# A change to a kernel

A Trainium2 kernel in Tile. Each change is traced through the code before it is run; then its result is given, and at the end why.

## The inputs

From the reference program:

~~~python
D_MODEL = 1024
BATCH = 1
SEQ = 256
DEPTH = 1
N_META = 16
CONV_CH = 512
CONV_KERNEL = 31
RWKV_WIDTH = 512
RWKV_HEAD = 64
RWKV_HEADS = RWKV_WIDTH // RWKV_HEAD
RANK_W = 64
RANK_A = 64
RANK_G = 128
N_BRANCH = 2
SHIFT_TOTAL = 3 * RWKV_WIDTH + RANK_W + RANK_A + RANK_G
IN_SPLITS = [CONV_CH, 2 * CONV_CH, 2 * CONV_CH + SHIFT_TOTAL]
IN_TOTAL = 2 * CONV_CH + SHIFT_TOTAL + N_BRANCH * D_MODEL
RWKV_SPLITS = [RWKV_WIDTH, 2 * RWKV_WIDTH, 3 * RWKV_WIDTH, 3 * RWKV_WIDTH + RANK_W, 3 * RWKV_WIDTH + RANK_W + RANK_A]
PEER_HEADS = 8
PEER_NKEYS = 128
PEER_EXPERTS = PEER_NKEYS * PEER_NKEYS
PEER_DHALF = 128
PEER_TOPK = 16
TOK_BLOCK = 256
RMS_EPS = 1e-6
LN_EPS = 1e-5
GN_EPS = 64e-5
DEPTH_2 = 2
N_MEM = 256
GLA_HEADS = 6
GLA_DK = 64
GLA_DV = 128
GLA_K = GLA_HEADS * GLA_DK
GLA_V = GLA_HEADS * GLA_DV
GLA_GATE_RANK = 16
GLA_TAU = 16.0
GLA_CHUNK = 64
SB_HEADS = 12
SB_DIM = 64
SB_W = SB_HEADS * SB_DIM
SB_BLOCK = 128
MEM_HEADS = 4
MEM_DIM = 64
PEER_KEYS = 128
def setup_inputs(seed=0):
    out = dict(first_inputs(seed))
    for name, value in second_inputs(seed + 1).items():
        if name != "x":
            out[name + "_2"] = value
    return out
def setup_inputs(seed=0):
    import zlib
    import numpy as np
    out = dict(_drawn_inputs(seed))
    spreads = {}
    factors = {'g_mix': 2.885,
     'conv_b': 2.915,
     'conv_ln_g': 3.823,
     'conv_ln_b': 3.883,
     'w_up': 6.371,
     'k_k': 3.321,
     'k_a': 2.985,
     'gn_g': 4.021,
     'gn_b': 4.138,
     'g_final': 4.083,
     'mem_2': 3.422,
     'a_b_gate_2': 4.829,
     'a_head_g_2': 4.441,
     'a_w_mem_kv_2': 3.774,
     'b_w_mem_kv_2': 4.361}
    for name, (base, spread) in spreads.items():
        noise = np.random.default_rng([zlib.crc32(name.encode()), seed]).standard_normal(out[name].shape)
        drawn = base * np.exp(spread * noise) if base else spread * noise
        out[name] = __import__('jax').numpy.asarray(drawn.astype(out[name].dtype))
    for name, factor in factors.items():
        out[name] = (out[name] * factor).astype(out[name].dtype)
    return out
~~~

## The kernel

This version passes the check below. Parts that the changes do not touch are left out, as marked.

~~~python
from contextlib import ExitStack, nullcontext
import concourse.bass as bass
import concourse.tile as tile
from concourse import mybir
F32 = mybir.dt.float32
F32R = mybir.dt.float32r
U32 = mybir.dt.uint32
I32 = mybir.dt.int32
AF = mybir.ActivationFunctionType
OP = mybir.AluOpType
AX = mybir.AxisListType
PSUM = bass.MemoryType.PSUM
TAIL = 3
# ... lines 14 to 29 left out
class Net:
    def __init__(self, ctx, nc, tc):
        self.nc, self.tc = nc, tc
        self.cst = ctx.enter_context(tc.tile_pool(name="cst", bufs=1))
        self.sp = ctx.enter_context(tc.tile_pool(name="sp", bufs=PARTS))
        self.xp = ctx.enter_context(tc.tile_pool(name="xp", bufs=1))
        self.ps = ctx.enter_context(tc.tile_pool(name="ps", bufs=2, space=PSUM))
        iota_i = self.sp.tile([128, 128], I32, tag="raw", name="iota_i", bufs=RAW)
        nc.gpsimd.iota(iota_i, pattern=[[1, 128]], base=0, channel_multiplier=0)
        self.iota = self.cst.tile([128, 128], F32, name="iota")
        nc.vector.tensor_copy(self.iota, iota_i)
        col_i = self.sp.tile([128, 1], I32, tag="raw", name="col_i", bufs=RAW)
        nc.gpsimd.iota(col_i, pattern=[[0, 1]], base=0, channel_multiplier=1)
        self.col = self.cst.tile([128, 1], F32, name="col")
        nc.vector.tensor_copy(self.col, col_i)
        self.ident = self.cst.tile([128, 128], F32, name="ident")
# ... lines 46 to 55 left out
    def stream(self, ap, n=1024):
        nc = self.nc
        raw = self.sp.tile([128, n], F32, tag="raw", name="raw", bufs=RAW)
        nc.sync.dma_start(raw, ap)
        hi = self.sp.tile([128, n], F32R, tag="hi", name="hi")
        lo = self.sp.tile([128, n], F32R, tag="lo", name="lo")
# ... lines 62 to 70 left out
        nc.vector.tensor_tensor(lo, src, hi.bitcast(F32), op=OP.subtract)
# ... lines 72 to 81 left out
    def proj_T(self, wblk, xh, xl, n):
        hi, lo = self.stream(wblk)
        pa = self.ps.tile([128, 512], F32, tag="a", name="pz", bufs=4)
        if self.mark is not None:
            self.mm8(pa[:, :n], hi, lo, xh, xl)
            return pa[:, :n]
        for c in range(8):
            s = slice(c * 128, c * 128 + 128)
            self.mm3(pa[:, :n], hi[:, s], lo[:, s], xh[:, c], xl[:, c], c == 0, c == 7)
        return pa[:, :n]
    def proj_T4(self, wblk, xh, xl):
        hi, lo = self.stream(wblk)
        pa = self.ps.tile([128, 2, 256], F32, tag="a", name="pz4", bufs=4)
        for j in range(2):
            for c in range(4):
                s = slice((j * 4 + c) * 128, (j * 4 + c) * 128 + 128)
                self.mm3(pa[:, j], hi[:, s], lo[:, s], xh[:, c], xl[:, c], c == 0, c == 3)
        return pa
    def proj_nat(self, wrows, xh, xl, order=None):
        order = order or range(wrows.shape[0])
        po = [self.ps.tile([128, 512], F32, tag="y", name="po", bufs=4) for i in range(4)]
        self.acc_nat(po, order, lambda c: (xh[:, c], xl[:, c], *self.stream(wrows[c])))
        return po
    def acc_nat(self, po, order, get):
# ... lines 106 to 108 left out
        def step(k, q, xh, xl, hi, lo):
# ... lines 110 to 112 left out
            mm(po[q], xh[:, ts], hi[:, h], start=f, stop=False)
            mm(po[q], xh[:, ts], lo[:, h], start=False, stop=False)
            mm(po[q], xl[:, ts], hi[:, h], start=False, stop=l)
# ... lines 116 to 120 left out
        for q in range(4):
            for i, o in enumerate(ops):
                step(nk - TAIL + i, q, *o)
    def rms_diag(self, pool, src, n):
        nc = self.nc
        st = pool.tile([128, 4], F32, tag="rs", name="rs", bufs=2)
        for i, x in enumerate(src):
            junk = pool.tile([128, x.shape[1]], F32, tag="junk", name="junk")
            nc.scalar.activation(junk[:n], x, AF.Square, accum_out=st[:n, i:i + 1])
        if len(src) == 2:
            nc.vector.tensor_tensor(st[:n, 0:1], st[:n, 0:1], st[:n, 1:2], op=OP.add)
        nc.scalar.activation(st[:n, 2:3], st[:n, 0:1], AF.Sqrt, scale=1.0 / 1024, bias=self.eps[RMS_EPS][:n])
        nc.vector.reciprocal(st[:n, 3:4], st[:n, 2:3])
        dg = pool.tile([128, 128], F32, tag="rdiag", name="rdiag", bufs=2)
        self.ready = nc.vector.tensor_scalar(dg[:n, :n], self.ident[:n, :n], st[:n, 3:4], None, op0=OP.mult)
        return st[:n, 3:4], dg[:n, :n]
    def to_xT(self, nat, xh, xl, col, diag=None, gvec=None, pool=None, n=128, halves=(0, 1), tag="a", defer=None):
        nc = self.nc
        for half in halves:
            pt = self.ps.tile([128, 4, 128], F32, tag=tag, name="ptr", bufs=4)
            for c in range(4):
                cc = half * 4 + c
                x = nat[:, cc * 128:cc * 128 + 128]
                if diag is None:
                    nc.tensor.transpose(pt[:, c, :n], x, self.ident[:n, :n])
                else:
                    nc.tensor.matmul(pt[:, c, :n], x, diag, start=True, stop=True)
            h = slice(half * 4, half * 4 + 4)
            src = pt[:, :, :n]
            if gvec is not None:
                xf = pool.tile([128, 4, 128], F32, tag="xf", name="xf", bufs=6)
                self.mark = nc.vector.tensor_tensor(xf[:, :, :n], src, gvec[:, h, None].to_broadcast([128, 4, n]),
                                                    op=OP.mult)
                src = xf[:, :, :n]
            hi, lo = xh[:, h, col:col + n], xl[:, h, col:col + n]
            if defer is None:
                self.split(hi, lo, src)
            else:
                nc.scalar.copy(hi, src)
                defer.append(lambda lo=lo, hi=hi, src=src: nc.vector.tensor_tensor(lo, src, hi.bitcast(F32),
# ... lines 161 to 207 stand in the diff
        V, S, PE = nc.vector, nc.scalar, nc.tensor
        NE = 0.60653065971263342
        with ExitStack() as ctx:
            mp = ctx.enter_context(tc.tile_pool(name="mp", bufs=1))
            vec = mp.tile([128, NV1], F32, name="vec")
            def vc(name, i=None):
                s = VO1[name]
                return vec[:, s] if i is None else vec[:, s.start + i:s.start + i + 1]
            xh = self.xp.tile([128, 8, 272], F32R, tag="xh", name="xh1")
            xl = self.xp.tile([128, 8, 272], F32R, tag="xl", name="xl1")
            with tc.tile_pool(name="st", bufs=1) as st:
                xs_ = []
                for tt in (1, 2, 0):
                    n = 16 if tt == 0 else 128
                    xi = st.tile([128, 1024], F32, tag="xi", name="xi", bufs=3)
                    nc.sync.dma_start(xi[:n], a["meta"] if tt == 0 else a["x"][tt * 128 - 128:tt * 128])
# ... lines 224 to 227 left out
                for tt, n, xi in xs_:
                    with tc.issue_after(self.ready.ins):
                        r, dg = self.rms_diag(st, [xi[:n]], n)
                        self.to_xT(xi[:n], xh, xl, 0 if tt == 0 else tt * 128 - 112, dg, vc("g_mix"), st, n=n,
# ... lines 232 to 235 left out
            cd = ctx.enter_context(tc.tile_pool(name="cd", bufs=1))
            f1x = ExitStack()
            f1 = f1x.enter_context(tc.tile_pool(name="f1", bufs=1))
            omu = f1.tile([128, 14], F32, name="omu")
            V.tensor_scalar(omu, vc("mu"), -1.0, 1.0, op0=OP.mult, op1=OP.add)
            zf = f1.tile([128, 14, 272], F32, name="zf")
            for n, i in enumerate((4, 5, 6, 7, 12, 13, 0, 1, 2, 3, 8, 9, 10, 11)):
                if n == PARTS:
                    self.mark = None
                pz = self.proj_T(a["w_in"][8 + i], xh, xl, 272)
                z = f1.tile([128, 273], F32, tag="z", name="z", bufs=3)
                nc.gpsimd.memset(z[:, 0:1], 0.0)
                S.copy(z[:, 1:], pz)
                S.activation(zf[:, i], pz, AF.Copy, scale=omu[:, i:i + 1])
                V.scalar_tensor_tensor(zf[:, i], z[:, 0:272], vc("mu", i), zf[:, i], op0=OP.mult, op1=OP.add)
            r_, k_, v_ = zf[:, 0:4], zf[:, 4:8], zf[:, 8:12]
# ... lines 252 to 254 left out
            V.tensor_scalar(h64s, m["h64"], 1.0 / 64, None, op0=OP.mult)
            on = mp.tile([128, 128], F32, name="on")
            nc.gpsimd.memset(on, 1.0 / 512)
            cu = cd.tile([128, 4, 302], F32, name="cu")
            nc.gpsimd.memset(cu[:, :, 0:30], 0.0)
            acc = mp.tile([128, 4, 256], F32, name="acc")
            def gate_proj(i):
                t = mp.tile([128, 256], F32, tag="gt", name="gt", bufs=2)
                S.copy(t, self.proj_T(a["w_in"][22 + i], xh[:, :, 16:], xl[:, :, 16:], 256))
# ... lines 264 to 267 left out
            def filler():
                for i in range(4):
                    pz = self.proj_T(a["w_in"][4 + i], xh, xl, 272)
                    S.activation(cu[:, i, 30:], pz, AF.Sigmoid)
                    yield
                    pz = self.proj_T(a["w_in"][i], xh, xl, 272)
                    V.tensor_tensor(cu[:, i, 30:], cu[:, i, 30:], pz, op=OP.mult)
                    yield
                for i in range(4):
                    for j in range(31):
                        V.scalar_tensor_tensor(acc[:, i], cu[:, i, 16 + j:272 + j], cw(j, i),
                                               acc[:, i] if j else vc("conv_b", i).to_broadcast([128, 256]),
                                               op0=OP.mult, op1=OP.add)
                        if j % 8 == 7:
                            yield
                    for q in (2 * i, 2 * i + 1):
                        gate_proj(q)
                        yield
                yield from conv_norm()
                for i in range(8, 16):
                    gate_proj(i)
                    yield
            def conv_norm():
                sq = cu.rearrange("p a t -> p (a t)")[:, :1024].rearrange("p (a t) -> p a t", a=4)
                pm = self.ps.tile([128, 512], F32, tag="y", name="pcm", bufs=4)
                for i in range(4):
                    PE.matmul(pm[:, :256], on, acc[:, i], start=i == 0, stop=i == 3)
                V.tensor_tensor(acc, acc, pm[:, None, :256].to_broadcast([128, 4, 256]), op=OP.subtract)
                S.activation(sq, acc, AF.Square)
                yield
                pm = self.ps.tile([128, 512], F32, tag="y", name="pcv", bufs=4)
                for i in range(4):
                    PE.matmul(pm[:, :256], on, sq[:, i], start=i == 0, stop=i == 3)
                rs = mp.tile([128, 256], F32, name="rsc")
                S.activation(rs, pm[:, :256], AF.Sqrt, bias=self.eps[LN_EPS])
                V.reciprocal(rs, rs)
                yield
                V.tensor_tensor(acc, acc, rs[:, None, :].to_broadcast([128, 4, 256]), op=OP.mult)
                for i in range(4):
                    S.activation(acc[:, i], acc[:, i], AF.Silu, scale=vc("conv_ln_g", i), bias=vc("conv_ln_b", i))
                yield
# ... lines 309 to 316 left out
            kk = f1.tile([128, 4, 272], F32, name="kk")
            sq = f1.tile([128, 4, 272], F32, tag="t1", name="sq", bufs=2)
            V.tensor_tensor(kk, k_, vc("k_k")[:, :, None].to_broadcast([128, 4, 272]), op=OP.mult)
            fl = lambda t: t.rearrange("p a t -> p (a t)")
            S.activation(fl(sq), fl(kk), AF.Square)
# ... lines 322 to 327 left out
            pt = self.ps.tile([128, 4, 128], F32, tag="y", name="pt8", bufs=4)
            for p in range(4):
                PE.transpose(pt[:8, p], hs[:, p], self.ident)
            S.copy(hsT[:8], pt[:8])
# ... lines 332 to 338 left out
            for p in range(4):
                pn = self.ps.tile([128, 512], F32, tag="y", name="pn", bufs=4)
                PE.matmul(pn[:, :272], hsT[:8, p], n8, start=True, stop=True)
                V.tensor_tensor(kk[:, p], kk[:, p], pn[:, :272], op=OP.mult)
# ... lines 343 to 347 left out
            F = {}
            for nme in ("ld", "av", "cs"):
                F[nme] = f1.tile([128, 4, 272], F32, name=nme)
            gg = mp.tile([128, 4, 256], F32, name="gg")
            for p in range(4):
                ps_ = slice(p * 128, p * 128 + 128)
                pw = self.ps.tile([128, 512], F32, tag="y", name="pw", bufs=4)
                PE.matmul(pw[:, :272], wu[0:64, ps_], tl[0:64], start=True, stop=True)
                S.activation(F["ld"][:, p], pw[:, :272], AF.Sigmoid, bias=vc("w0", p))
                pw = self.ps.tile([128, 512], F32, tag="y", name="pw", bufs=4)
                PE.matmul(pw[:, :272], wu[64:128, ps_], zf[64:128, 12], start=True, stop=True)
                S.activation(F["av"][:, p], pw[:, :272], AF.Sigmoid, bias=vc("a0", p))
            fill(1)
            V.tensor_scalar(fl(F["ld"]), fl(F["ld"]), -NE, None, op0=OP.mult)
            d0 = f1.tile([128, 272], F32, name="d0")
            nc.gpsimd.memset(d0, 1.0)
            nc.gpsimd.memset(d0[:, 0:1], 0.0)
            nc.gpsimd.memset(d0[:, 16:272].rearrange("p (n c) -> p n c", c=64)[:, :, 0], 0.0)
            for p in range(4):
                V.tensor_tensor_scan(F["cs"][:, p], d0, F["ld"][:, p], 0.0, op0=OP.mult, op1=OP.add)
            fill(1)
            k2 = f1.tile([128, 4, 272], F32, name="k2")
            V.scalar_tensor_tensor(k2, F["av"], -1.0, vc("k_a")[:, :, None].to_broadcast([128, 4, 272]),
                                   op0=OP.add, op1=OP.mult)
            V.scalar_tensor_tensor(fl(k2), fl(k2), 1.0, fl(k_), op0=OP.add, op1=OP.mult)
            bb = F["av"]
            V.tensor_tensor(fl(bb), fl(bb), fl(kk), op=OP.mult)
# ... lines 375 to 412 stand in the diff
            for p in range(4):
                V.scalar_tensor_tensor(rk[:, p], r_[:, p, 16:], vc("r_k", p), k2[:, p, 16:], op0=OP.mult, op1=OP.mult)
            for q in range(2):
                pb = self.ps.tile([128, 2, 256], F32, tag="y", name="pbon", bufs=4)
                for p in range(2):
                    PE.matmul(pb[:, p], m["h64"], rk[:, 2 * q + p], start=True, stop=True)
                V.tensor_tensor(bonus[:, 2 * q:2 * q + 2], pb, v_[:, 2 * q:2 * q + 2, 16:], op=OP.mult)
            for p in range(4):
                pw = self.ps.tile([128, 512], F32, tag="y", name="pw", bufs=4)
                PE.matmul(pw[:, :256], gu[:, p * 128:p * 128 + 128], sg, start=True, stop=True)
                S.copy(gg[:, p], pw[:, :256])
            fill(1)
            f1x.close()
# ... lines 426 to 566 stand in the diff
                while gens:
                    for g in list(gens):
                        try:
                            next(g)
                        except StopIteration:
                            gens.remove(g)
            st_ = {}
            def later(g, k):
                for _ in range(k):
                    yield
                yield from g
            lockstep(prepare(0), prepare(1), prepare(2), prepare(3))
            lockstep(sequence(0, 4, st_), later(prepare(4),6))
            lockstep(sequence(4, 5, st_))
            chx.close()
            if stop == "O":
                nc.sync.dma_start(a["dbg"], O)
                return
            tx = ctx.enter_context(tc.tile_pool(name="tx", bufs=1))
            for q in range(2):
                s2 = slice(2 * q, 2 * q + 2)
                pm = self.ps.tile([128, 2, 256], F32, tag="y", name="pgm", bufs=4)
                for p in range(2):
                    PE.matmul(pm[:, p], h64s, O[:, 2 * q + p], start=True, stop=True)
                V.tensor_tensor(O[:, s2], O[:, s2], pm, op=OP.subtract)
            so = tx.tile([128, 4, 256], F32, tag="sq", name="so", bufs=2)
            S.activation(so, O, AF.Square)
            pm = self.ps.tile([128, 512], F32, tag="y", name="pgv", bufs=4)
            for p in range(4):
                PE.matmul(pm[:8, :256], hs[:, p], so[:, p], start=p == 0, stop=p == 3)
            g8 = tx.tile([8, 256], F32, name="g8")
            S.activation(g8, pm[:8, :256], AF.Sqrt, scale=1.0 / 64, bias=self.eps[GN_EPS][:8])
            V.reciprocal(g8, g8)
            for q in range(2):
                s2 = slice(2 * q, 2 * q + 2)
                pm = self.ps.tile([128, 2, 256], F32, tag="y", name="pgr", bufs=4)
                for p in range(2):
                    PE.matmul(pm[:, p], hsT[:8, 2 * q + p], g8, start=True, stop=True)
                V.tensor_tensor(O[:, s2], O[:, s2], pm, op=OP.mult)
            for p in range(4):
                V.tensor_scalar(O[:, p], O[:, p], vc("gn_g", p), vc("gn_b", p), op0=OP.mult, op1=OP.add)
            V.tensor_tensor(O, O, bonus, op=OP.add)
            V.tensor_tensor(O, O, gg, op=OP.mult)
            oh, ol = (tx.tile([128, 4, 256], F32R, name="oy" + x) for x in "hl")
            self.split(oh, ol, O)
# ... lines 612 to 625 stand in the diff
                t = tx.tile([128, 2, 256], F32, tag="tg", name="tg", bufs=2)
                V.tensor_tensor(t, gb[:, s2], pz, op=OP.mult)
                V.tensor_tensor(ga[:, s2], ga[:, s2], t, op=OP.add)
                self.split(mh[:, s2], ml[:, s2], ga[:, s2])
            hx = []
            grow = self.rows(tx, a["g_ffn_row"], "g")
            for tt in range(2):
                h = tx.tile([128, 1024], F32, tag="h1t", name="h1t", bufs=2)
                nc.sync.dma_start(h, a["x"][tt * 128:tt * 128 + 128])
                hx.append(h)
            po = self.proj_nat(a["w_o"], mh, ml)
            self.add_rms(tx, hx, po, grow, xh_out, xl_out)
            for tt in range(2):
                nc.gpsimd.dma_start(a["h1"][tt * 128:tt * 128 + 128], hx[tt])
    def rows(self, pool, src, tag):
        t = pool.tile([128, 1024], F32, tag=tag, name="row" + tag)
        self.nc.gpsimd.dma_start(t, src.partition_broadcast(128))
# ... lines 643 to 650 left out
    def add_rms(self, pool, s, po, grow, xh, xl, norm=False):
        V = self.nc.vector
        late = []
        for tt in range(2):
            t = s[tt]
            H = [slice(i * 512, i * 512 + 512) for i in range(2)]
            for i in range(2):
                V.tensor_tensor(t[:, H[i]], t[:, H[i]], po[2 * tt + i], op=OP.add)
            r, dg = self.rms_diag(pool, [t[:, h] for h in H], 128)
            tg = pool.tile([128, 1024], F32, tag="tgr", name="tgr", bufs=2)
            for h in H:
                self.mark = V.tensor_tensor(tg[:, h], t[:, h], grow[:, h], op=OP.mult)
            if xh is not None:
# ... lines 664 to 669 left out
    def add_ln(self, pool, s, po, a, which, xh=None, xl=None, dst=None):
        nc, V = self.nc, self.nc.vector
# ... lines 672 to 674 left out
        H = [slice(i * 512, i * 512 + 512) for i in range(2)]
        late = []
        for tt in range(2):
            t = s[tt]
            st = pool.tile([128, 2, 6], F32, tag="lnst", name="lnst", bufs=2)
            mv = pool.tile([128, 4], F32, tag="lnmv", name="lnmv", bufs=2)
            for i, c in enumerate(H):
                V.scalar_tensor_tensor(t[:, c], t[:, c], ALPHA, po[2 * tt + i], op0=OP.mult, op1=OP.add)
                V.bn_stats(st[:, i], t[:, c])
            V.bn_aggr(mv[:, 0:2], st)
            nc.scalar.activation(mv[:, 2:3], mv[:, 1:2], AF.Sqrt, bias=self.eps[LN_EPS])
            for c in H:
                V.scalar_tensor_tensor(t[:, c], t[:, c], mv[:, 0:1], grow[:, c], op0=OP.subtract, op1=OP.mult)
            V.reciprocal(mv[:, 3:4], mv[:, 2:3])
            for i, c in enumerate(H):
                self.mark = V.scalar_tensor_tensor(t[:, c], t[:, c], mv[:, 3:4], brow[:, c], op0=OP.mult, op1=OP.add)
                if xh is not None:
                    self.to_xT(t, xh, xl, tt * 128, halves=(i,), tag="ay"[tt], defer=late)
                else:
                    nc.sync.dma_start(dst[tt * 128:tt * 128 + 128, c], t[:, c])
            if xh is not None and dst is not None:
                nc.gpsimd.dma_start(dst[tt * 128:tt * 128 + 128], t)
# ... lines 697 to 699 left out
    def mem_kv(self, mp, a, wk, wv):
        nc, S = self.nc, self.nc.scalar
        mh, ml = (mp.tile([128, 8, 256], F32R, name="mem" + x) for x in "hl")
        for i in range(2):
            raw = self.sp.tile([128, 4, 256], F32, tag="raw", name="memr", bufs=RAW)
            nc.sync.dma_start(raw, a["memT"][:, 4 * i:4 * i + 4])
            self.split(mh[:, 4 * i:4 * i + 4], ml[:, 4 * i:4 * i + 4], raw)
# ... lines 707 to 711 left out
        for c4 in range(2):
            hi, lo = self.stream(wv[c4])
# ... lines 714 to 722 left out
    def mem_attention(self, mp, kT, vm, qmT, fh, fl_):
        nc, V, S, PE = self.nc, self.nc.vector, self.nc.scalar, self.nc.tensor
        mT = mp.tile([128, 2, 256], F32, name="moT")
        pT = {(pr, h): mp.tile([128, 2, 256], F32, name=f"mpT{pr}{h}") for pr in range(2) for h in range(2)}
        def finish(pr, h, tt, e):
            ts = slice(tt * 128, tt * 128 + 128)
            pt = self.ps.tile([128, 2, 128], F32, tag="a", name="pmt", bufs=4)
# ... lines 730 to 733 left out
        for pr in range(2):
            for h in range(2):
                H = slice(h * 64, h * 64 + 64)
                for tt in range(2):
                    ts = slice(tt * 128, tt * 128 + 128)
                    pz = self.ps.tile([128, 512], F32, tag="a", name="pms", bufs=4)
                    PE.matmul(pz[:, :256], qmT[H, pr, ts], kT[H, pr], start=True, stop=True)
                    st = mp.tile([128, 4], F32, tag="mst", name="mst", bufs=2)
# ... lines 742 to 753 left out
        for pr in range(2):
            po = self.ps.tile([128, 512], F32, tag="a", name="pmo", bufs=4)
            for h in range(2):
                H = slice(h * 64, h * 64 + 64)
# ... lines 758 to 763 left out
    def proj_v(self, wrows, xh, xl, out, fill):
        po = [self.ps.tile([128, 512], F32, tag="y", name="po", bufs=4) for i in range(4)]
        for c in range(8):
            hi, lo = self.stream(wrows[c], 768)
# ... lines 768 to 779 left out
    def mixer_a(self, a, first, xh, xl, xh_out, xl_out, dst):
        nc, tc = self.nc, self.tc
        V, S, PE = nc.vector, nc.scalar, nc.tensor
        v2 = self.vec2
        with tc.tile_pool(name="fa", bufs=1) as fp, tc.tile_pool(name="mm", bufs=1) as mm, \
                tc.tile_pool(name="ma", bufs=1) as mp:
            W = a["a_w_inT"]
# ... lines 787 to 790 left out
            hi, lo = self.stream(a["a_w_glr"], 128)
# ... lines 792 to 822 left out
            E = mp.tile([128, 3, 3, 256], F32, name="E")
# ... lines 824 to 836 left out
            for p in range(3):
                pz = self.proj_T(W[p], xh, xl, 256)
                V.scalar_tensor_tensor(qd[:, p], pz, 0.125, E[:, 0, p], op0=OP.mult, op1=OP.mult)
                fill()
                pz = self.proj_T(W[3 + p], xh, xl, 256)
# ... lines 842 to 844 left out
            cm = mp.tile([128, 128], F32, name="cmask")
# ... lines 846 to 850 left out
            for hd in range(6):
                p, H = hd // 2, slice((hd % 2) * 64, (hd % 2) * 64 + 64)
# ... lines 853 to 858 left out
            for tt in range(2):
                pt = self.ps.tile([128, 3, 128], F32, tag="y", name="pkt", bufs=4)
# ... lines 861 to 864 left out
            for n in range(3):
                T = slice((n % 2) * 64, (n % 2) * 64 + 64)
                pd = self.ps.tile([128, 3, 128], F32, tag="y", name="pdu", bufs=4)
                for p in range(3):
                    for h in range(2):
                        H = slice(h * 64, h * 64 + 64)
# ... lines 871 to 880 left out
            for hd in range(6):
                p, H = hd // 2, slice((hd % 2) * 64, (hd % 2) * 64 + 64)
                po = self.ps.tile([128, 512], F32, tag="y", name="pgo", bufs=4)
# ... lines 884 to 913 left out
            po = self.proj_nat(a["a_w_out"], fh, fl_, (6, 7, 0, 1, 2, 3, 4, 5))
# ... lines 915 to 923 left out
    def mixer_b(self, a, first, xh, xl, xh_out, xl_out, dst):
        nc, tc = self.nc, self.tc
        V, S, PE = nc.vector, nc.scalar, nc.tensor
        with tc.tile_pool(name="fb", bufs=1) as fp, tc.tile_pool(name="mm", bufs=1) as mm, \
                tc.tile_pool(name="mb", bufs=1) as mp:
            W = a["b_wT"]
# ... lines 930 to 952 left out
            sp = mp.tile([128, 12, 384], F32, name="sp")
# ... lines 954 to 961 left out
            for p in range(6):
# ... lines 963 to 966 left out
                for j in range(2):
                    hd, H = 2 * p + j, slice(j * 64, j * 64 + 64)
                    pz = self.ps.tile([128, 512], F32, tag="y", name="psz", bufs=4)
# ... lines 970 to 976 left out
            for p in range(6):
                po = self.ps.tile([128, 512], F32, tag="y", name="pso", bufs=4)
                for j in range(2):
                    hd, H = 2 * p + j, slice(j * 64, j * 64 + 64)
# ... lines 981 to 996 left out
            po = self.proj_nat(a["b_w_out"], fh, fl_, (6, 7, 0, 1, 2, 3, 4, 5))
            self.add_ln(fp, res, po, a, (1, 0), xh_out, xl_out, dst)
    def peer(self, xh, xl, wq, skT, uT, v, rate=1.3, dve_a=2):
        nc, tc = self.nc, self.tc
        V = nc.vector
        NS = 88
        with ExitStack() as ctx:
            cp = ctx.enter_context(tc.tile_pool(name="cp", bufs=1))
            wp = ctx.enter_context(tc.tile_pool(name="wp", bufs=2))
            C = cp.tile([128, 128 * 256], F32, name="C")
            C3 = C.rearrange("p (b t) -> p b t", t=256)
            base = NS * 256
# ... lines 1009 to 1028 left out
                    A = wp.tile([128, 4, 128], F32, tag="A", name="A")
# ... lines 1030 to 1062 left out
                raw = self.sp.tile([128, 1024], F32, tag="raw", name="skr", bufs=RAW)
# ... lines 1064 to 1109 left out
                ch = wp.tile([128, 256], F32R, tag="ch", name="ch", bufs=TAIL)
# ... lines 1111 to 1127 left out
        V = self.nc.vector
# ... lines 1129 to 1139 left out
        V = nc.vector
# ... lines 1141 to 1146 left out
        for a0, a1, nb, o in ((0, 1, 16, 0), (1, 4, 8, 16), (4, 8, 4, 40), (8, 16, 1, 56)):
# ... lines 1148 to 1155 left out
        gt = pick[:, 2].rearrange("p (h k) -> p h k", k=16)
# ... lines 1157 to 1169 left out
        V.tensor_scalar(t, a, 8.0, 8.0, op0=OP.mult, op1=OP.add)
        V.scalar_tensor_tensor(t, a, 16.0, t, op0=OP.mult, op1=OP.min)
        V.tensor_scalar(u, a, 4.0, 24.0, op0=OP.mult, op1=OP.add)
        V.scalar_tensor_tensor(u, a, 48.0, u, op0=OP.add, op1=OP.min)
        V.tensor_tensor(t, t, u, op=OP.min)
        V.tensor_tensor(b, pf, t, op=OP.subtract)
# ... lines 1176 to 1190 left out
        V.tensor_reduce(sm, gt, axis=AX.X, op=OP.add)
        V.reciprocal(sm, sm)
        V.tensor_tensor(gt, gt, sm[:, :, None].to_broadcast([128, 8, 16]), op=OP.mult)
        pt = self.ps.tile([128, 512], F32, tag="y", name="pt", bufs=4)
# ... lines 1195 to 1213 left out
    src = {"g_mix": g("g_mix")[0], "g_ffn": g("g_ffn")[0], "conv_b": g("conv_b")[0], "conv_ln_g": g("conv_ln_g")[0],
           "conv_ln_b": g("conv_ln_b")[0], "mu": g("mu_shift")[0], "w0": g("w0")[0], "a0": g("a0")[0],
           "k_k": g("k_k")[0], "k_a": g("k_a")[0], "r_k": g("r_k")[0].reshape(-1), "gn_g": g("gn_g")[0],
           "gn_b": g("gn_b")[0], "conv_w": g("conv_w")[0].reshape(-1)}
    A = {}
# ... lines 1219 to 1231 left out
    src = {"b_gate": g("a_b_gate_2")[0], "head_g": g("a_head_g_2")[0].reshape(-1)}
# ... lines 1233 to 1261 left out
def build(nc, tc, a):
    with ExitStack() as ctx:
# ... lines 1264 to 1276 left out
        py = peer(0, x)
# ... lines 1278 to 1283 left out
        py = peer(1, y)
# ... lines 1285 to 1290 left out
        py = peer(2, y)
        with tc.tile_pool(name="fc", bufs=1) as fp:
# ... lines 1293 to 1307 left out
~~~

## The check

Each version is built for the chip and then run in the instruction-level simulator with its race detector on. The run must end, and the outputs must be finite and agree with the reference within bounds. A version can fail by a data race, a semaphore race, a deadlock, NaN or inf, wrong values, a read of memory that it has not written, or a refusal by the build. The simulator fills memory that was never written with NaN and refuses most reads of bytes that still belong to an earlier tile. Tile gives a tile its slot at its first write; tiles of one tag take their slots in the order in which the code first writes them, while other ready work may be reordered; a deadlock over slots is found when the kernel is built.

## Change 1, to the kernel above

~~~diff
--- before.py
+++ after.py
@@ -161,47 +161,36 @@
                                                                                    op=OP.subtract))
     def bmask(self, pool, tp):
         nc, V = self.nc, self.nc.vector
-        ci = tp.tile([128, 128], I32, name="ci")
+        ci = tp.tile([128, 64], I32, name="ci")
         pi = tp.tile([128, 1], I32, name="pi")
-        nc.gpsimd.iota(ci, pattern=[[1, 128]], base=0, channel_multiplier=0)
+        nc.gpsimd.iota(ci, pattern=[[1, 64]], base=0, channel_multiplier=0)
         nc.gpsimd.iota(pi, pattern=[[0, 1]], base=0, channel_multiplier=1)
-        x = tp.tile([128, 128], I32, name="xorm")
-        V.tensor_tensor(x, ci, pi.to_broadcast([128, 128]), op=OP.bitwise_xor)
-        sh = tp.tile([128, 128], I32, name="sh")
-        xf = tp.tile([128, 7, 128], F32, name="xfm")
-        for k in range(7):
+        V.tensor_scalar(pi, pi, 63, None, op0=OP.bitwise_and)
+        x = tp.tile([128, 64], I32, name="xorm")
+        V.tensor_tensor(x, ci, pi.to_broadcast([128, 64]), op=OP.bitwise_xor)
+        sh = tp.tile([128, 64], I32, name="sh")
+        xf = tp.tile([128, 6, 64], F32, name="xfm")
+        for k in range(6):
             V.tensor_scalar(sh, x, k, None, op0=OP.logical_shift_right)
             V.tensor_copy(xf[:, k], sh)
-        gt = tp.tile([128, 128], F32, name="gt")
-        lt = tp.tile([128, 128], F32, name="lt")
-        V.tensor_scalar(gt, self.iota, self.col, None, op0=OP.is_gt)
-        V.tensor_scalar(lt, self.iota, self.col, None, op0=OP.is_lt)
-        m = {}
-        def new(name, k, val, other):
-            t = pool.tile([128, 128], F32, name=name)
-            if other is None:
-                V.tensor_scalar(t, xf[:, k], float(val), None, op0=OP.is_equal)
-            else:
-                V.scalar_tensor_tensor(t, xf[:, k], float(val), other, op0=OP.is_equal, op1=OP.mult)
-            m[name] = t
-        for k in range(1, 6):
-            new(f"lo{k}", k, 1, lt)
-        new("up0", 0, 1, gt)
-        new("s64", 6, 0, gt)
-        new("s16", 4, 0, gt)
-        new("h64", 6, 0, None)
-        for name in ("c64", "e64"):
-            m[name] = pool.tile([128, 64], F32, name=name)
         cm = tp.tile([128, 1], F32, name="cm")
         V.tensor_scalar(cm, self.col, 64.0, -64.0, op0=OP.is_ge, op1=OP.mult)
         V.tensor_tensor(cm, cm, self.col, op=OP.add)
-        V.tensor_scalar(m["c64"], self.iota[:, :64], cm, None, op0=OP.is_ge)
-        V.tensor_scalar(m["e64"], self.iota[:, :64], cm, None, op0=OP.is_equal)
-        m["e16"] = pool.tile([128, 16], F32, name="e16")
-        c16 = tp.tile([128, 1], F32, name="c16")
-        V.tensor_scalar(c16, self.col, 16.0, -16.0, op0=OP.is_ge, op1=OP.mult)
-        V.tensor_tensor(c16, c16, self.col, op=OP.add)
-        V.tensor_scalar(m["e16"], self.iota[:, :16], c16, None, op0=OP.is_equal)
+        m = {}
+        for name, op in (("gt", OP.is_gt), ("ge", OP.is_ge), ("lt", OP.is_lt), ("eq", OP.is_equal)):
+            m[name] = pool.tile([128, 64], F32, name="m" + name)
+            V.tensor_scalar(m[name], self.iota[:, :64], cm, None, op0=op)
+        def new(name, k, val, other):
+            m[name] = pool.tile([128, 64], F32, name=name)
+            V.scalar_tensor_tensor(m[name], xf[:, k], float(val), other, op0=OP.is_equal, op1=OP.mult)
+        for k in range(1, 6):
+            new(f"lo{k}", k, 1, m["lt"])
+        new("up0", 0, 1, m["gt"])
+        m["h64"] = pool.tile([128, 128], F32, name="h64")
+        hc = tp.tile([128, 128], F32, name="hc")
+        V.tensor_scalar(hc, self.iota, 64.0, None, op0=OP.is_ge)
+        V.tensor_scalar(cm, self.col, 64.0, None, op0=OP.is_ge)
+        V.tensor_scalar(m["h64"], hc, cm, None, op0=OP.is_equal)
         return m
     def block1(self, a, xh_out, xl_out, stop=None):
         nc, tc = self.nc, self.tc
@@ -375,38 +364,30 @@
             fill(1)
             cs, ld = F["cs"], F["ld"]
             xs = lambda t: t[:, :, 16:272].rearrange("p a (n c) -> p a n c", c=64)
-            bd, bm = {}, {}
-            for nme in ("bb", "kb", "kr", "vv"):
-                bd[nme] = cd.tile([128, 4, 4, 2, 64], F32, tag="bd_" + nme, name="bd_" + nme)
-                bm[nme] = cd.tile([128, 4, 2, 16], F32, name="bm_" + nme)
-                nc.gpsimd.memset(bd[nme], 0.0)
-                nc.gpsimd.memset(bm[nme], 0.0)
             H = (slice(0, 64), slice(64, 128))
-            def bdmul(nme, x, e):
-                for h in range(2):
-                    V.tensor_tensor(bm[nme][H[h], :, h], x[H[h], :, 0:16], e[H[h], :, 0:16], op=OP.mult)
-                    V.tensor_tensor(bd[nme][H[h], :, :, h], xs(x)[H[h]], xs(e)[H[h]], op=OP.mult)
-            KR = cd.tile([128, 4, 4, 2, 64], F32, name="KR")
+            op_ = {}
+            for nme in ("bb", "kb", "vv", "kk", "rr"):
+                op_[nme] = cd.tile([128, 4, 5, 64], F32, tag="op_" + nme, name="op_" + nme)
+                nc.gpsimd.memset(op_[nme][:, :, 0, 0:48], 0.0)
+            def prod(nme, x, e):
+                V.tensor_tensor(op_[nme][:, :, 0, 48:], x[:, :, 0:16], e[:, :, 0:16], op=OP.mult)
+                V.tensor_tensor(op_[nme][:, :, 1:], xs(x), xs(e), op=OP.mult)
             V.tensor_tensor(fl(ld), fl(cs), fl(ld), op=OP.subtract)
             S.activation(fl(ld), fl(ld), AF.Exp)
             E = f1.tile([128, 4, 272], F32, tag="t1", name="E", bufs=2)
             S.activation(fl(E), fl(cs), AF.Exp, scale=-1.0)
-            KM = cd.tile([128, 4, 16], F32, name="KM")
-            V.tensor_tensor(KM, kk[:, :, 0:16], ld[:, :, 0:16], op=OP.mult)
-            V.tensor_tensor(KR[:, :, :, 0], xs(kk), xs(ld), op=OP.mult)
-            bdmul("bb", bb, E)
+            prod("kk", kk, ld)
+            prod("bb", bb, E)
             fill(1)
-            bdmul("kb", k2, E)
+            prod("kb", k2, E)
             E = f1.tile([128, 4, 272], F32, tag="t1", name="E", bufs=2)
             S.activation(fl(E), fl(cs), AF.Exp)
-            V.tensor_tensor(KR[:, :, :, 1], xs(r_), xs(E), op=OP.mult)
+            V.tensor_tensor(op_["rr"][:, :, 1:], xs(r_), xs(E), op=OP.mult)
             Pc = cd.tile([128, 4, 5], F32, name="Pc")
             V.tensor_copy(Pc[:, :, 0:1], E[:, :, 15:16])
             V.tensor_copy(Pc[:, :, 1:5], xs(E)[:, :, :, 63])
-            for h in range(2):
-                S.copy(bm["vv"][H[h], :, h], v_[H[h], :, 0:16])
-                S.copy(bd["vv"][H[h], :, :, h], xs(v_)[H[h]])
-                S.copy(bd["kr"][H[h], :, :, h], KR[H[h], :, :, 0])
+            S.copy(op_["vv"][:, :, 0, 48:], v_[:, :, 0:16])
+            S.copy(op_["vv"][:, :, 1:], xs(v_))
             fill(1)
             bonus = mp.tile([128, 4, 256], F32, name="bonus")
             rk = f1.tile([128, 4, 256], F32, tag="t1", name="rk", bufs=2)
@@ -426,141 +407,92 @@
             chx = ExitStack()
             ch = chx.enter_context(tc.tile_pool(name="ch", bufs=1))
             O = mp.tile([128, 4, 256], F32, name="O")
-            chunks = [None, 0, 1, 2, 3]
             pre = {}
-            zb = {}
-            for nme, nb in (("Vb", 3), ("Ub", 1), ("Tb", 1)):
-                zb[nme] = [ch.tile([128, 4, 2, 64], F32, name=f"{nme}{i}") for i in range(nb)]
-                for t in zb[nme]:
-                    nc.gpsimd.memset(t, 0.0)
-            def halves(dst, src, scale=None):
-                for h in range(2):
-                    if scale is None:
-                        S.copy(dst[H[h], :, h], src[H[h]])
-                    else:
-                        S.activation(dst[H[h], :, h], src[H[h]], AF.Copy, scale=scale)
+            bc4 = lambda t: t[:, None].to_broadcast([128, 4, 64])
+            def tiles(out, *terms):
+                n = len(terms)
+                for p in range(4):
+                    for i, (l, r) in enumerate(terms):
+                        for h in H:
+                            rr = r[h] if len(r.shape) == 2 else r[h, p]
+                            PE.matmul(out[h, p], l[h, p], rr, start=i == 0, stop=i == n - 1)
+            def yp(nm):
+                return self.ps.tile([128, 4, 64], F32, tag="y", name="yp" + nm, bufs=4)
             def prepare(ci):
-                n = chunks[ci]
-                C_ = 16 if n is None else 64
-                R = 2 * C_
                 nm = f"c{ci}"
-                bdn = lambda x: (bm[x].rearrange("p a h c -> p a (h c)") if n is None
-                                 else bd[x][:, :, n].rearrange("p a h c -> p a (h c)"))
-                h4 = lambda t: t[:R, :R].rearrange("p (h c) -> p h c", h=2)[:, None].to_broadcast([R, 4, 2, C_])
-                eC = m["e16" if n is None else "e64"][:R]
-                bc = lambda t: t[:, :, None, :].to_broadcast([R, 4, 2, C_])
-                v4 = lambda t: t.rearrange("p a (h c) -> p a h c", h=2)
-                rw = lambda tag, w, bufs=2: ch.tile([R, 4, w], F32, tag=tag + ("m" if n is None else ""), name=tag + nm,
-                                                    bufs=1 if n is None else bufs)
-                yp = lambda w: self.ps.tile([128, 4, w], F32, tag="y", name="yp" + nm, bufs=4)
+                rw = lambda tag, bufs=4: ch.tile([128, 4, 64], F32, tag=tag, name=tag + nm, bufs=bufs)
                 D = {}
-                kr = KM if n is None else KR[:, :, n].rearrange("p a x c -> p a (x c)")
-                W_ = C_ if n is None else R
+                o = {x: t[:, :, ci] for x, t in op_.items()}
                 for x, out in (("bb", "A"), ("kb", "Lk")):
-                    pl = yp(128)
-                    for p in range(4):
-                        PE.matmul(pl[:R, p, :W_], bdn(x)[:, p], kr[:, p], start=True, stop=True)
-                    t = rw(out, R, 3)
-                    V.tensor_tensor(v4(t), bc(pl[:R, :, :C_]), h4(m["s16" if n is None else "s64"]), op=OP.mult)
-                    D[out] = t
-                    if n is not None:
-                        t = rw("Ar" + x, C_, 3)
-                        V.tensor_tensor(t, pl[:R, :, 64:], m["c64"][:, None, :].to_broadcast([R, 4, 64]), op=OP.mult)
-                        D["Ar" + x] = t
+                    pl = yp(nm)
+                    tiles(pl, (o[x], o["kk"]))
+                    D[out] = rw(out)
+                    V.tensor_tensor(D[out], pl, bc4(m["gt"]), op=OP.mult)
+                    if ci:
+                        pl = yp(nm)
+                        tiles(pl, (o[x], o["rr"]))
+                        D["Ar" + x] = rw("Ar" + x)
+                        V.tensor_tensor(D["Ar" + x], pl, bc4(m["ge"]), op=OP.mult)
                     yield
                 A = D["A"]
-                W = rw("W", R, 3)
-                V.tensor_tensor(W, A, m["up0"][:R, None, :R].to_broadcast([R, 4, R]), op=OP.mult)
-                V.tensor_tensor(W, self.ident[:R, None, :R].to_broadcast([R, 4, R]), W, op=OP.subtract)
+                W = rw("W")
+                V.tensor_tensor(W, A, bc4(m["up0"]), op=OP.mult)
+                V.tensor_tensor(W, bc4(m["eq"]), W, op=OP.subtract)
                 yield
-                nl = 3 if n is None else 5
-                for k in range(1, nl + 1):
-                    pm = yp(64)
-                    for p in range(4):
-                        PE.matmul(pm[:R, p, :C_], W[:, p], eC, start=True, stop=True)
-                    M = rw("M", C_, 3)
-                    S.copy(M, pm[:R, :, :C_])
+                for k in range(1, 6 if ci else 4):
+                    pm = yp(nm)
+                    tiles(pm, (W, m["eq"]))
+                    M = rw("M")
+                    S.copy(M, pm)
                     yield
-                    pz = yp(64)
-                    for p in range(4):
-                        PE.matmul(pz[:R, p, :C_], A[:, p], M[:, p], start=True, stop=True)
-                    Zb = rw("Zb", R, 3)
-                    V.tensor_tensor(v4(Zb), bc(pz[:R, :, :C_]), h4(m[f"lo{k}"]), op=OP.mult)
+                    pz = yp(nm)
+                    tiles(pz, (A, M))
+                    Zb = rw("Zb")
+                    V.tensor_tensor(Zb, pz, bc4(m[f"lo{k}"]), op=OP.mult)
                     yield
-                    pw = yp(128)
-                    for p in range(4):
-                        PE.matmul(pw[:R, p, :R], Zb[:, p], W[:, p], start=True, stop=True)
-                    V.tensor_tensor(W, W, pw[:R, :, :R], op=OP.subtract)
+                    pw = yp(nm)
+                    tiles(pw, (Zb, W))
+                    V.tensor_tensor(W, W, pw, op=OP.subtract)
                     yield
                 D["W"] = W
-                for x in ("bb", "kb"):
-                    pt = yp(128)
-                    for p in range(4):
-                        PE.transpose(pt[:R, p], bdn(x)[:, p], self.ident)
-                    t = rw("T" + x, 128, 3)
-                    S.copy(t, pt[:R])
-                    D["T" + x] = t
+                for x in ("bb", "kb", "vv"):
+                    pt = yp(nm)
+                    tiles(pt, (o[x], m["eq"]))
+                    D["T" + x] = rw("T" + x)
+                    S.copy(D["T" + x], pt)
                     yield
-                pt = yp(64)
-                for p in range(4):
-                    PE.matmul(pt[:R, p], bdn("vv")[:, p], m["e64"], start=True, stop=True)
-                D["Vs"] = rw("Vs", 64, 3)
-                S.copy(D["Vs"], pt[:R])
-                if n is not None:
-                    D["Vb"] = zb["Vb"][ci % 3]
-                    halves(D["Vb"], pt)
                 pre[ci] = D
-                yield
             def sequence(first, last, st):
-                f2 = lambda t: t.rearrange("p a h c -> p a (h c)")
                 for ci in range(first, last):
-                    D, n = pre[ci], chunks[ci]
-                    C_ = 16 if n is None else 64
-                    R = 2 * C_
+                    D = pre[ci]
+                    o = {x: t[:, :, ci] for x, t in op_.items()}
                     nm = f"s{ci}"
-                    yp = lambda: self.ps.tile([128, 4, 64], F32, tag="y", name="ys" + nm, bufs=4)
-                    py_ = yp()
-                    for p in range(4):
-                        PE.matmul(py_[:R, p], D["Lk"][:, p], D["Vs"][:, p], start=True, stop=n is None)
-                        if n is not None:
-                            PE.matmul(py_[:R, p], f2(bd["kr"][:, p, n:n + 1])[:, 0], st["T"][:, p],
-                                      start=False, stop=True)
-                    Y = ch.tile([R, 4, 64], F32, tag="Y", name="Y" + nm, bufs=2)
-                    S.copy(Y, py_[:R])
+                    py_ = yp(nm)
+                    tiles(py_, (D["Lk"], D["Tvv"]), *([(o["kk"], st["T"])] if ci else []))
+                    Y = ch.tile([128, 4, 64], F32, tag="Y", name="Y" + nm, bufs=2)
+                    S.copy(Y, py_)
                     yield
-                    pu = yp()
-                    for p in range(4):
-                        PE.matmul(pu[:R, p], D["W"][:, p], Y[:, p], start=True, stop=True)
-                    U = ch.tile([R, 4, 64], F32, tag="U", name="U" + nm, bufs=2)
-                    V.tensor_scalar(U, pu[:R], -1.0, None, op0=OP.mult)
-                    if n is not None:
-                        Ub = zb["Ub"][0]
-                        halves(Ub, pu, -1.0)
+                    pu = yp(nm)
+                    tiles(pu, (D["W"], Y))
+                    U = ch.tile([128, 4, 64], F32, tag="U", name="U" + nm, bufs=2)
+                    V.tensor_scalar(U, pu, -1.0, None, op0=OP.mult)
                     yield
                     Tn = None
-                    if n != 3:
-                        pt = yp()
-                        for p in range(4):
-                            PE.matmul(pt[:, p], D["Tbb"][:, p], U[:, p], start=True, stop=False)
-                            PE.matmul(pt[:, p], D["Tkb"][:, p], D["Vs"][:, p], start=False, stop=True)
+                    if ci != 4:
+                        pt = yp(nm)
+                        tiles(pt, (D["Tbb"], U), (D["Tkb"], D["Tvv"]))
                         Tn = ch.tile([128, 4, 64], F32, tag="Ts", name="T" + nm, bufs=2)
                         pcb = Pc[:, :, ci:ci + 1].to_broadcast([128, 4, 64])
-                        if n is None:
+                        if ci == 0:
                             V.tensor_tensor(Tn, pt, pcb, op=OP.mult)
                         else:
                             V.tensor_tensor(Tn, st["T"], pt, op=OP.add)
                             V.tensor_tensor(Tn, Tn, pcb, op=OP.mult)
-                    if n is not None:
-                        po = yp()
-                        for p in range(4):
-                            PE.matmul(po[:, p], f2(st["Tb"])[:, p], KR[:, p, n, 1], start=True, stop=False)
-                            PE.matmul(po[:, p], f2(Ub)[:, p], D["Arbb"][:, p], start=False, stop=False)
-                            PE.matmul(po[:, p], f2(D["Vb"])[:, p], D["Arkb"][:, p], start=False, stop=True)
-                        S.copy(O[:, :, n * 64:n * 64 + 64], po)
-                    if n != 3:
-                        st["T"] = Tn
-                        st["Tb"] = zb["Tb"][0]
-                        halves(st["Tb"], Tn)
+                    if ci:
+                        po = yp(nm)
+                        tiles(po, (st["T"], o["rr"]), (U, D["Arbb"]), (D["Tvv"], D["Arkb"]))
+                        S.copy(O[:, :, ci * 64 - 64:ci * 64], po)
+                    st["T"] = Tn
                     yield
             def lockstep(*gens):
                 gens = list(gens)
@@ -612,14 +544,14 @@
             fill(100)
             ch_, cl_ = (tx.tile([128, 4, 256], F32R, name="cy" + x) for x in "hl")
             self.split(ch_, cl_, acc)
-            ga, gb = (cd.tile([128, 8, 256], F32, tag=t, name="gate") for t in ("bd_vv", "bd_kr"))
+            ga, gb = (cd.tile([128, 8, 256], F32, tag=t, name="gate") for t in ("op_vv", "op_kk"))
             for i, g in enumerate((ga, gb)):
                 nc.sync.dma_start(g, gates[:, 8 * i:8 * i + 8])
                 S.activation(g, g, AF.Sigmoid)
             for q in range(4):
                 pz = self.proj_T4(a["w_conv_out"][q], ch_, cl_)
                 V.tensor_tensor(ga[:, 2 * q:2 * q + 2], ga[:, 2 * q:2 * q + 2], pz, op=OP.mult)
-            mh, ml = (cd.tile([128, 8, 256], F32R, tag=t, name="mx") for t in ("bd_bb", "bd_kb"))
+            mh, ml = (cd.tile([128, 8, 256], F32R, tag=t, name="mx") for t in ("op_bb", "op_kb"))
             for q in range(4):
                 s2 = slice(2 * q, 2 * q + 2)
                 pz = self.proj_T4(a["w_rwkv_out"][q], oh, ol)
~~~

### Trace

1. Diff, in order.
- `bmask`: masks shrink to [128,64], `pi` is ANDed with 63, `xf` has 6 levels. New masks are `gt/ge/lt/eq` (names `mgt`…); `h64` is rebuilt at [128,128]; `s64/s16/c64/e64/e16` are gone.
- Operands: `bd_*`, `bm_*`, `KR`, `KM` become five `op_*` tiles [128,4,5,64] in `cd`; chunk 0 holds the 16 meta tokens at columns 48..63.
- `prepare`/`sequence`: the block-diagonal 128-row matmuls become pairs of 64x64 matmuls through `tiles`. `ch` tags become [128,4,64], mostly 4 buffers; `Vb/Ub/Tb` are gone.
- Tail: gate and mx tiles take tags `op_vv, op_kk, op_bb, op_kb`.

2. Masks. `cm` = col, minus 64 where col>=64, so partition 70 gives 6. `mgt` is free > cm, `mlt` free < cm, `mge` free >= cm, `meq` identity in each half. Old `s64` was gt times same 64-block, so its 64-wide halves equal `mgt`. `x` = ci ^ (pi & 63), at most 63. At k=5, x>>5 is 0 or 1, and `lo5` is (x>>5)==1 times lt. `up0` is x==1 times gt. These equal the diagonal blocks of the former masks. `h64`: (iota>=64)==(col>=64) is 1 on the diagonal blocks, as (x>>6)==0 was. The last write of `cm` follows its four readers on Vector, and tracked dependencies hold it behind them.

3. Is the AND legal? `V.tensor_scalar(pi, pi, 63, None, op0=OP.bitwise_and)` acts on int32 SBUF in and out with an integer immediate. In the Trainium skill's "Raw-bit mode", AND is exact on the 32-bit lane and the immediate is a raw pattern. The neighbouring shift takes the same form, with k as an integer. `pi` is written by iota before it, and the xor reads it after.

4. Initialised bytes. For `bb, kb, vv, kk`, chunk 0 gets 0:48 from memset and 48: from `prod` or `S.copy`; chunks 1..4 come from `xs`. For `rr`, 0:48 is memset and chunks 1..4 are written, but [.,.,0,48:] never is. Is it read? `prepare(0)` forms the slice `o["rr"]`, but `tiles(pl, (o[x], o["rr"]))` sits under `if ci:`, and the `po` product in `sequence` also sits under `if ci:`. Slicing reads nothing, so those bytes stay untouched.

5. Shapes. `op_[nme][:, :, 1:]` is [128,4,4,64], and `xs(x)` is 16:272 split into 4x64, giving the same. In `tiles`, `meq` has a shape of length 2 and gives `r[h]`, 64x64; other right operands have length 3 and give `r[h,p]`. For h = 64:128, left and right both start at partition 64, and so does the output.

6. Do the chunk-0 levels suffice? Live indices are 48..63, which differ only in bits 0..3. `up0` covers bit 0, and range(1,4) covers bits 1,2,3. Columns 0..47 of bb and kk are zero, so A is zero there and W is identity. Tvv, Lk and Y rows 0..47 are zero. Chunks 1..4 use k=1..5, covering bits 0..5.

7. Algebra, with matmul as l.T @ r. pl[s,t] = sum_k bb[k,s]kk[k,t], masked t>s: the old A. M = W.T@I. pz = A.T@M, masked by lo. pw = Zb.T@W. These are the old steps per head. Tbb[s,k] replaces the transpose. Tvv[s,v] replaces `Vs`. Y[t,v] = Lk.T@V + kk.T@T. U = -(W.T@Y). Tn takes Tbb.T@U + Tkb.T@V. po[v,t] = T.T@rr + U.T@Arbb + V.T@Arkb. `st["T"] = Tn` comes after po, so po reads the old state. `Pc[:, :, ci]`: index 0 is token 15, indices 1..4 are chunk ends, unchanged. O columns `ci*64-64`: ci=1 gives 0:64, ci=4 gives 192:256, all 256 written.

8. Accumulation flags. For po at p=0 the order is term 0 h0 start, term 0 h1 start, term 1 h0, h1, term 2 h0, h1. Two groups are open in one bank. Does the second start clear the first's bits? By the Trainium skill's PSUM page the zero region is bank x quadrants written: h0 covers quadrants 0,1 and h1 covers 2,3, so neither touches the other. At p=1, start clears bits after p=0 of the same half has stopped; its data remains. p=3 is the same.

9. Bank conflict between row tiles. h0 has row tile 0..63 and writes partitions 0..63; h1 has row tile 64..127 and writes 64..127; both lie in one bank and can overlap in time. The skill quotes AWS's warning that different row tiles must not access one bank at once, but its measured collision for TensorE pairs is one bank x quadrant, and each partition's bank is a separate RAM. No quadrant is shared here. Partial sums reaching one quadrant always come from a single row tile. This does not close completely: a checker working per whole bank would object. Readers (S.copy, V) of the full tile depend on all its matmuls.

10. Slots in `ch`. Lockstep over prepare(0..3) allocates four A, Lk and W; Arbb and Arkb exist only for chunks 1..4, exactly four tiles. M and Zb rotate: chunk 0's level-2 M is the fifth and takes the place of its level-1 M, whose reader pz came before in code. `later(prepare(4),6)` starts in round 7. Sequence ci=0 occupies rounds 1..3, reading Lk0 and Tvv0 (round 1), W0 (2), Tbb0, Tkb0, Tvv0 (3). Lk4 in round 8 and the T tiles much later displace tiles already read. W4 comes in round 9. Chunk 4's levels then run alone after sequence ends in round 12, with M and Zb free. `pre[4]` is set before `sequence(4, 5)`. No new tile's first write precedes the last reader of the slot it needs.

11. Ts has 2 buffers: T at ci replaces T at ci-2, last read by po of ci-1. Y and U are shorter-lived. PSUM tag "y" has 4 buffers; every yp tile is drained before the next is requested by the same generator. At ci=4, `st["T"]` becomes None and is read no more.

12. Tail tags. The gate tile is 8 KiB and `op_vv` 5 KiB; a slot takes the maximum, 8 KiB. Last readers of op_vv and op_kk are in prepare/sequence, ahead of the gate DMA in code. `cd`: formerly 42.25 KiB for these buffers, now 37. `ch`: 40 + 6 KiB, less than before. No space question remains.

13. Leftover names. Printed code after the change uses only `m["h64"]` outside the rewritten functions; `hs` is built in left-out lines and stays undecided. `H` remains the tuple of slices when `tiles` runs. The Vector operations on [128,4,64] all start at partition 0, so no quadrant mismatch arises.

14. Weighing: masks, padding, state order, initialised bytes and slots all agree with the old arithmetic. The riskiest new access is the pair of row tiles writing one bank in `PE.matmul(out[h, p], l[h, p], rr, ...)`; the shared index `h` keeps them in disjoint quadrants. The forecast is a pass, with a bank conflict the main residual risk.

Verdict before the run: it passes the check (chance of passing: 80 in 100).

### Result

The version passed the check.

## Why change 1 passed

A near version deadlocked:

~~~text
DeadlockException: Deadlock detected!
Tile Ac3_1193 (needed by I-1194, InstTensorTensor from kernel.py::430) is waiting for a slot of tag 'A' of pool 'ch' (bufs=3); all of that tag's slots are held by Ac0_1138, Ac1_1149, Ac2_1171.
Tile Lkc3_1270 (needed by I-1271, InstTensorTensor from kernel.py::430) is waiting for a slot of tag 'Lk' of pool 'ch' (bufs=3); all of that tag's slots are held by Lkc0_1215, Lkc1_1226, Lkc2_1248.
Tile gate_3332 (needed by I-3334, InstDMACopy from kernel.py::549) is waiting for a slot of tag 'op_vv' of pool 'cd' (bufs=1); all of that tag's slots are held by op_vv_978.
[cut]
~~~

From that version to this one:

~~~diff
--- before.py
+++ after.py
@@ -421,5 +421,5 @@
             def prepare(ci):
                 nm = f"c{ci}"
-                rw = lambda tag, bufs=3: ch.tile([128, 4, 64], F32, tag=tag, name=tag + nm, bufs=bufs)
+                rw = lambda tag, bufs=4: ch.tile([128, 4, 64], F32, tag=tag, name=tag + nm, bufs=bufs)
                 D = {}
                 o = {x: t[:, :, ci] for x, t in op_.items()}
~~~

The weakest place is the slot count. `lockstep(prepare(0), prepare(1), prepare(2), prepare(3))` gives each chunk its first `A` before any returns to its level loop, where `tiles(pz, (A, M))` still reads it. `Lk` lives longer, until `sequence` reads it, and `sequence` is written only after this lockstep. Four tiles of one tag are therefore live at once.

The old kernel kept chunk 0 apart through `tag=tag + ("m" if n is None else "")`, so three slots served chunks 1 to 3. The change merges the tags, and `bufs=4` in `rw` supplies the fourth slot. Chunk 4 comes through `later(prepare(4),6)`: its `A` is written in round 7 and its `Lk` in round 8, while `Lk` of chunk 0 is last read in round 1.

The near version differs only in `bufs=3`. Its message names `Ac3` waiting on `Ac0`, `Ac1`, `Ac2`, and `Lkc3` likewise. The wait of `gate` on `op_vv` is likely downstream, since the readers of `op_vv` never finish.

The deciding rule comes from the check's text and the message: slots go at first write, in code order within a tag. Each is held until its tile's last use, here its last reader.

The trace in hindsight. Step 10 decided it: four `A`, `Lk` and `W` in the first lockstep, and four `Arbb` and `Arkb` in all, against four slots.

One false detail there: "Chunk 4's levels then run alone after sequence ends in round 12". Level 1 takes rounds 10, 11 and 12, beside `sequence` for ci=3; only levels 2 to 5 run alone. The slots still suffice.

Step 13 left `hs` open because its lines are left out; the pass settles that for this check. Step 9's doubt, two row tiles writing disjoint quadrants of one bank, is settled for the checker only. The Trainium skill quotes AWS's bank-wide warning but measures collisions within one bank and quadrant; the chip case was not run.

To carry over. When a change merges the pool tags of work that used separate ones, count the tiles of each tag live at once across generators run in lockstep, including those read only by a later phase, and compare that with `bufs`.
